# A change to a kernel

A Trainium2 kernel in Tile. Each change is traced through the code before it is run; then its result is given, and at the end why.

## The inputs

From the reference program:

~~~python
D_MODEL = 1024
BATCH = 1
SEQ = 2048
DEPTH = 1
HEAD_DIM = 64
A_HEADS = 6
A_WIDTH = A_HEADS * HEAD_DIM
DILATED_PATTERNS = ((128, 1), (512, 4), (2048, 16))
B_HEADS = 6
B_NOPE = 64
B_ROPE = 32
B_VDIM = 64
Q_RANK = 192
KV_RANK = 128
B_WIDTH = B_HEADS * B_VDIM
ROPE_THETA = 10000.0
QBLOCK = 128
C_GROUPS = 4
C_GROUP_DIM = 64
C_WIDTH = C_GROUPS * C_GROUP_DIM
CHUNK = 128
MIX_WIDTH = A_WIDTH + B_WIDTH + C_WIDTH
D_FF = 4 * D_MODEL
ALPHA = (2 * DEPTH) ** 0.25
BETA = (8 * DEPTH) ** -0.25
EPS = 1e-5
NEG_INF = -1e30
OFF_CQ = 3 * A_WIDTH
OFF_CKV = OFF_CQ + Q_RANK
OFF_KPE = OFF_CKV + KV_RANK
OFF_U = OFF_KPE + B_ROPE
OFF_V = OFF_U + C_WIDTH
P_IN = OFF_V + C_WIDTH
kernel_name = 'hybrid_dilated_mla_sgu_deepnorm_encoder'
_first_inputs = setup_inputs
_narrow_inputs = setup_inputs
~~~

The reference program's inputs, by name, type and shape:

~~~text
x: float32 [1, 2048, 1024]
w_in: float32 [1, 1024, 2016]
q_norm: float32 [1, 192]
w_q_up: float32 [1, 192, 576]
kv_norm: float32 [1, 128]
w_kv_up: float32 [1, 128, 768]
sgu_ln_g: float32 [1, 256]
sgu_ln_b: float32 [1, 256]
sgu_w: float32 [1, 4, 128, 128]
sgu_b: float32 [1, 4, 128]
mix_norm: float32 [1, 1024]
w_out: float32 [1, 1024, 1024]
ln1_g: float32 [1, 1024]
ln1_b: float32 [1, 1024]
w_ff1: float32 [1, 1024, 4096]
b_ff1: float32 [1, 4096]
w_ff2: float32 [1, 4096, 1024]
b_ff2: float32 [1, 1024]
ln2_g: float32 [1, 1024]
ln2_b: float32 [1, 1024]
~~~

## The kernel

This version passes the check below. Parts that the changes do not touch are left out, as marked.

~~~python
import math
from contextlib import ExitStack
import numpy as np
import concourse.bass as bass
import concourse.tile as tile
from concourse import mybir
from concourse._compat import with_exitstack
from concourse.masks import make_identity
F32 = mybir.dt.float32
F32R = mybir.dt.float32r
AF = mybir.ActivationFunctionType
ALU = mybir.AluOpType
AX = mybir.AxisListType
PSUM = bass.MemoryType.PSUM
DRAM = bass.MemoryType.DRAM
S = 2048
DM = 1024
DFF = 4096
P = 128
NH = 6
HD = 64
EPS = 1e-5
ALPHA = 2.0 ** 0.25
TB = 512
NB = S // TB
NT = S // P
KD = DM // P
SLOPES = [float(np.float32(2.0 ** (-8.0 * (i + 1) / NH))) for i in range(NH)]
# ... lines 29 to 35 stand in the diff
G_GAP = 3
G_STEP = 2
# ... lines 38 to 49 stand in the diff
@with_exitstack
def hybrid_layer(ctx: ExitStack, tc: tile.TileContext, a):
    nc = tc.nc
    act, dve, pool, pe, sp = nc.scalar, nc.vector, nc.gpsimd, nc.tensor, nc.sync
    def sbuf(es, name, side="left", bufs=1):
        return es.enter_context(tc.tile_pool(name=name, bufs=bufs, side=side, reuse_waits="tile"))
    cpool = sbuf(ctx, "const")
    sm = sbuf(ctx, "small", bufs=2)
    dpool = ctx.enter_context(tc.tile_pool(name="scratch", bufs=1, space=DRAM))
    ppool = ctx.enter_context(tc.tile_pool(name="psum", bufs=1, space=PSUM))
    BANKS = dict(st=3, mx=4, av=1)
    def bank(kind, nm, shape=(P, TB)):
        return ppool.tile(list(shape), F32, tag=kind, name=nm, bufs=BANKS[kind])
    ident = cpool.tile([P, P], F32, name="ident")
    make_identity(nc, ident)
    ones = cpool.tile([P, 2], F32, name="ones")
    pool.memset(ones, 1.0)
    mhalf = cpool.tile([P, 16], F32, name="mhalf")
    pool.memset(mhalf, -0.5)
    dt_ = lambda shape, nm: dpool.tile(shape, F32, name=nm)
    r_d = [dt_([2, TB], f"r_d{i}") for i in range(NB)]
    qa_d = [[dt_([P, S], f"qa_d{i}{x}") for x in "hl"] for i in range(3)]
    ka_d = [[dt_([P, S], f"ka_d{i}{x}") for x in "hl"] for i in range(3)]
    va_d = dt_([S, NH * HD], "va_d")
    qn_d = [dt_([P, S], f"qn_d{i}") for i in range(3)]
    kn_d = [dt_([P, S], f"kn_d{i}") for i in range(3)]
    qp_d = [dt_([P, S], f"qp_d{i}") for i in range(2)]
    kp_d = dt_([32, S], "kp_d")
    uv_d = [dt_([P, 4, TB], f"uv_d{i}") for i in range(NB)]
    vb_d = dt_([3, P, NT, P], "vb_d")
    y_d = [[dt_([P, TB], f"y_d{i}_{b}") for b in range(NB)] for i in range(8)]
    x1T_d = [dt_([P, KD, S // 2], f"x1T_d{i}") for i in range(2)]
    xb_d = [dt_([TB, DM], f"xb_d{i}") for i in range(NB)]
    hid_d = [[dt_([P, 4, TB], f"hid_d{i}_{j}") for j in range(NB)] for i in range(8)]
    def dma(out, in_):
        sp.dma_start(f(out) if out.dtype == F32R else out, f(in_) if in_.dtype == F32R else in_)
    def put(out, in_):
        act.dma_start(f(out) if out.dtype == F32R else out, f(in_) if in_.dtype == F32R else in_)
    def mm3(ps, wh, wl, xh, xl, first, last, reopen=False):
        pe.matmul(ps, wh, xh, start=first, stop=False, skip_group_check=reopen)
        pe.matmul(ps, wl, xh, start=False, stop=False, skip_group_check=reopen)
        pe.matmul(ps, wh, xl, start=False, stop=last, skip_group_check=reopen)
    def rstd(sp_pool, out, var, n, scale, tag):
        t = sp_pool.tile([P, 16], F32, tag=tag, name=tag)
        dve.tensor_scalar(t[:, :n], var, scale, EPS, ALU.mult, ALU.add)
        pool.tensor_tensor(out, t[:, :n], mhalf[:, :n], op=ALU.pow)
    def bcast(ap, n=P):
        return ap.to_broadcast([n, ap.shape[-1]])
    def load_x(pl, b, eng, bufs=1):
        xs = []
        for k in range(KD):
# ... lines 101 to 104 left out
            act.copy(xh, xr)
            eng.tensor_tensor(xl, xr, f(xh), op=ALU.subtract)
            xs.append((xh, xl))
        return xs
    def load_wf(pl, nm, src, tag, bufs, w=1024, two=False, raw=None):
        wr = (raw or pl).tile([P, 1024], F32, tag="wfr", name=f"wfr{nm}", bufs=2)
        if two:
            dma(wr[0:64, :w], src)
            dma(wr[64:128, :w], src)
# ... lines 114 to 120 left out
    def latent_columns():
        with ExitStack() as es:
# ... lines 123 to 154 left out
            def norm(b, craw):
                cn = [op.tile([P, 3, TB], F32R, tag=f"cn{x}", name=f"cn{x}{b}", bufs=1) for x in "hl"]
                for g, tiles in ((0, (0, 1)), (1, (2,))):
                    rb = op.tile([P, TB], F32, tag="rb", name=f"rb{b}{g}")
# ... lines 159 to 173 left out
            def spill(src, dst, nm):
                st = op.tile([P, TB], F32, tag="st", name=f"sp{nm}", bufs=4)
                act.copy(st, src)
                put(dst, st)
            def rotate(pe_, sw, rows, tb, dst, nm, cs):
                t1 = op.tile([P, TB], F32, tag="st", name=f"rt1{nm}", bufs=4)
                t2 = op.tile([P, TB], F32, tag="st", name=f"rt2{nm}", bufs=4)
# ... lines 181 to 184 left out
            def up_project(b, craw, cn, ws):
                w0, w1, w2 = ws
# ... lines 187 to 190 left out
                kr = op.tile([P, TB], F32, tag="st", name=f"kr{b}", bufs=4)
                dve.tensor_copy(kr[0:32], craw[64:96, 1])
                ks = op.tile([P, TB], F32, tag="st", name=f"ks{b}", bufs=4)
# ... lines 194 to 217 left out
                for t in range(4):
# ... lines 219 to 221 left out
                    st = op.tile([P, TB], F32, tag="st", name=f"spv{b}_{t}", bufs=4)
# ... lines 223 to 225 left out
            def gating_columns(b, xs, i):
# ... lines 227 to 232 left out
                st = op.tile([P, TB], F32, tag="st", name=f"tm{i}_{b}", bufs=4)
                act.copy(st, ps)
                yield
                pt = bank("mx", f"pt{i}_{b}", (P, 4, P))
# ... lines 237 to 241 left out
            ws = [load_wf(wp, "c0", a["wf"][0], "wc", 7)]
# ... lines 243 to 269 left out
    def projection():
        with ExitStack() as es:
# ... lines 272 to 284 left out
                wsr = op.tile([P, 4, P], F32, tag="st", name="wsr")
# ... lines 286 to 288 left out
            def token_major(ps, nm):
                st = op.tile([P, TB], F32, tag="st", name=f"tm{nm}")
                act.copy(st, ps)
                pt = bank("mx", f"pt{nm}", (P, 4, P))
# ... lines 293 to 295 left out
            def gate(b, UV):
                U, V = UV[:, :, 0:256], UV[:, :, 256:512]
# ... lines 298 to 307 left out
                for j in range(4):
                    dve.scalar_tensor_tensor(V[:, j], V[:, j], mv[:, j, 0:1], lng, ALU.subtract, ALU.mult)
                    dve.scalar_tensor_tensor(V[:, j], V[:, j], rv[:, j:j + 1], lnb, ALU.mult, ALU.add)
                    act.copy(vh[:, j], V[:, j])
                    yield
                for j in range(4):
                    pool.tensor_tensor(vl[:, j], V[:, j], f(vh[:, j]), op=ALU.subtract)
                    if j % 2:
                        yield
                for q in range(2):
                    ps = bank("mx", f"psc{b}_{q}", (P, 2, 4, 64))
                    for g2 in range(2):
                        g = 2 * q + g2
                        gs = slice(g * 64, (g + 1) * 64)
                        mm3(ps[:, g2], wsh[:, g], wsl[:, g], vh[:, :, gs], vl[:, :, gs], True, True)
                        dve.scalar_tensor_tensor(U[:, :, gs], ps[:, g2], bs[:, g:g + 1], U[:, :, gs], ALU.add, ALU.mult)
                    yield
                sc = op.tile([P, 4], F32, tag="sc", name=f"sc{b}")
                for j in range(4):
                    jk = op.tile([P, 256], F32, tag="jk", name=f"jk{b}_{j}", bufs=1)
                    dve.tensor_tensor_reduce(jk, U[:, j], U[:, j], 1.0, 0.0, ALU.mult, ALU.add, sc[:, j:j + 1])
                rc = op.tile([P, 4], F32, tag="rc", name=f"rc{b}")
                rstd(op, rc, sc, 4, 1.0 / 256, "rst")
                yield
                for j in range(4):
                    dve.tensor_scalar(U[:, j], U[:, j], rc[:, j:j + 1], None, ALU.mult)
                yield
                for ft in range(2):
                    pt = bank("mx", f"pst{b}_{ft}")
                    for j in range(4):
                        pe.transpose(pt[:, j * P:(j + 1) * P], U[:, j, ft * P:(ft + 1) * P], ident)
                    st = op.tile([P, TB], F32, tag="st", name=f"sty{b}_{ft}")
                    act.copy(st, pt)
                    put(y_d[6 + ft][b], st)
                    yield
            def gates():
                for b in range(NB):
                    UV = up.tile([P, 4, 512], F32, tag="UV", name=f"UV{b}")
                    dma(UV, uv_d[b])
                    for _ in range(G_GAP):
                        yield
                    yield from gate(b, UV)
            side = [gates()]
            def step_side():
                while side:
                    if next(side[0], 1) == 1:
                        side.pop(0)
                    else:
                        return
            for b in range(NB):
                tb = slice(b * TB, (b + 1) * TB)
                xs = load_x(xp, b, dve, 10)
                for i in range(4, 13):
                    w = load_wf(wp, f"{b}_{i}", a["wf"][3 + i], "w", 2)
                    if b == 0 and i == 4:
                        consts()
                    ps = bank("mx", f"psp{b}_{i}")
                    for k in range(KD):
                        kc = slice(k * P, (k + 1) * P)
                        mm3(ps, w[0][:, kc], w[1][:, kc], xs[k][0], xs[k][1], k == 0, k == KD - 1)
                        if k % G_STEP == 0:
                            step_side()
                        if k < KD - 1:
                            yield
                    if i < 10:
# ... lines 373 to 380 stand in the diff
                        hp = i - 10
                        pt = token_major(ps, f"{b}_{i}")
                        va = op.tile([P, 4, P], F32, tag="va", name=f"va{b}_{i}")
                        act.copy(va, pt)
                        dma(va_d[tb, hp * P:(hp + 1) * P].rearrange("(t p) c -> p t c", p=P), va)
                    yield
            while side:
                step_side()
    def latent(done):
        SC = 96.0 ** -0.5
        LAG = LLAG
        es, es0 = ExitStack(), ExitStack()
        qp = sbuf(es, "mq", "right", 3)
        ep = sbuf(es, "me", "right", ME)
        fp = sbuf(es, "mf", "right")
        kp = sbuf(es, "mk1", "right")
        k0 = sbuf(es0, "mk0", "right")
        dp = es.enter_context(tc.tile_pool(name="md", bufs=3, space=DRAM))
        sets = (k0, kp)
        K = [[sets[i].tile([97, S], F32R, name=f"K{x}{i}") for x in "HL"] for i in range(2)]
        VV = {}
        vraw = {}
        def split_k(t, rows, raw, c):
            act.copy(t[0][rows, c], raw[rows])
            dve.tensor_tensor(t[1][rows, c], raw[rows], f(t[0][rows, c]), op=ALU.subtract)
        def load_k(h, b):
            tb = slice(b * TB, (b + 1) * TB)
            raw = qp.tile([96, TB], F32, tag="raw", name=f"kr{h}_{b}", bufs=2)
            dma(raw[0:64], kn_d[h // 2][(h % 2) * 64:(h % 2) * 64 + 64, tb])
            rows = slice(0, 64)
            if h < 2:
                dma(raw[64:96], kp_d[:, tb])
                rows = slice(0, 96)
                if b == 0:
                    pool.memset(f(K[h][0][96:97]), 1.0)
            return lambda: split_k(K[h % 2], rows, raw, tb)
        def load_v(h, c):
            if c == 0:
                VV[h] = sets[h % 2].tile([P, NT, P], F32R, tag="VV", name=f"VV{h}")
            raw = qp.tile([P, 8, 64], F32, tag="vraw", name=f"vraw{h}_{c}", bufs=1)
            t = slice(8 * c, 8 * c + 8)
            dma(raw, vb_d[h // 2][:, t, (h % 2) * 64:(h % 2) * 64 + 64])
            def split():
                act.copy(VV[h][:, t, 0:64], raw)
                pool.tensor_tensor(VV[h][:, t, 64:128], raw, f(VV[h][:, t, 0:64]), op=ALU.subtract)
            return split
        def load_q(h, b):
            tb = slice(b * TB, (b + 1) * TB)
            s = dict(h=h, b=b)
            raw = qp.tile([96, TB], F32, tag="raw", name=f"qr{h}_{b}", bufs=2)
            dma(raw[0:64], qn_d[h // 2][(h % 2) * 64:(h % 2) * 64 + 64, tb])
            dma(raw[64:96], qp_d[h // 4][(h % 4) * 32:(h % 4) * 32 + 32, tb])
            for x in "HL":
                s["Q" + x] = qp.tile([97, TB], F32R, tag=f"Q{x}", name=f"Q{x}{h}_{b}")
            def split():
                act.copy(s["QH"][0:96], raw)
                dve.tensor_tensor(s["QL"][0:96], raw, f(s["QH"][0:96]), op=ALU.subtract)
            s["split"] = split
            s["m16"] = qp.tile([P, 4, 4], F32, tag="m16", name=f"m16{h}_{b}")
            s["c"] = 0
            return s
        def max_to(s, lim):
            kh = K[s["h"] % 2][0]
            while s["c"] < lim:
                c = s["c"]
                qt, kc = c // 4, c % 4
                ps = bank("mx", f"mx{s['h']}_{s['b']}_{c}")
                pe.matmul(ps, s["QH"][0:96, qt * P:(qt + 1) * P], kh[0:96, kc * TB:(kc + 1) * TB], start=True, stop=True)
                dve.tensor_reduce(s["m16"][:, qt, kc:kc + 1], ps, AX.X, ALU.max)
                s["c"] = c + 1
                if c == 15:
                    m4 = qp.tile([P, 4], F32R, tag="m4", name=f"m4{s['h']}_{s['b']}")
                    dve.tensor_reduce(m4, s["m16"], AX.X, ALU.max, negate=True)
                    mr = dp.tile([1, TB], F32, tag="mr", name=f"mr{s['h']}_{s['b']}")
                    dma(mr.rearrange("o (n p) -> (o p) n", p=P), f(m4))
                    dma(f(s["QH"][96:97, :]), mr)
        def score(s, kt):
            h, b = s["h"], s["b"]
            kk = slice(kt * P, (kt + 1) * P)
            kh, kl = K[h % 2]
            nm = f"{h}_{b}_{kt}"
            st = bank("st", f"st{nm}")
            pe.matmul(st, kl[0:96, kk], s["QH"][0:96], start=True, stop=False)
            pe.matmul(st, kh[0:96, kk], s["QL"][0:96], start=False, stop=False)
            pe.matmul(st, kh[0:97, kk], s["QH"][0:97], start=False, stop=True)
            pr = ep.tile([P, TB], F32, tag="pr", name=f"pr{nm}")
            ph = ep.tile([P, TB], F32R, tag="ph", name=f"ph{nm}")
            pl = ep.tile([P, TB], F32R, tag="pl", name=f"pl{nm}")
            act.activation(pr, st, AF.Exp, scale=SC)
            act.activation(ph, st, AF.Exp, scale=SC)
            pool.tensor_tensor(pl, pr, f(ph), op=ALU.subtract)
            if kt == 0:
                s["pr"] = pr
            else:
                if kt == 1:
                    s["ac"] = fp.tile([P, TB], F32, tag="ac", name=f"ac{nm}", bufs=2)
                eng = pool if "dilated" in done and kt % 16 in AC_POOL else dve
                eng.tensor_tensor(s["ac"], s["pr"] if kt == 1 else s["ac"], pr, op=ALU.add)
            return s, kt, ph, pl
        def value(s, kt, ph, pl):
            h, b = s["h"], s["b"]
            if kt == 0:
                s["av"] = bank("av", f"av{h}_{b}")
            pe.matmul(s["av"], VV[h][:, kt], ph, start=(kt == 0), stop=False)
            pe.matmul(s["av"], VV[h][:, kt], pl, start=False, stop=(kt == NT - 1))
            if kt == NT - 1:
                finish(s)
        due = []
        def finish(s):
            h, b = s["h"], s["b"]
            nm = f"{h}_{b}"
            a1 = fp.tile([64, TB], F32, tag="a1", name=f"a1{nm}")
            act.copy(a1, s["av"][64:128])
            y = fp.tile([64, TB], F32, tag="y", name=f"y{nm}", bufs=2)
            dve.tensor_tensor(y, s["av"][0:64], a1, op=ALU.add)
            rc = fp.tile([P, 4], F32, tag="rc", name=f"rc{nm}")
            rb = fp.tile([64, TB], F32, tag="rbc", name=f"rbc{nm}")
            def den():
                dn = bank("mx", f"dn{nm}")
                for j in range(4):
                    pe.matmul(dn[:, j:j + 1], s["ac"][:, j * P:(j + 1) * P], ones[:, 0:1], start=True, stop=True)
                dve.reciprocal(rc, dn[:, 0:4])
                rd = dp.tile([1, TB], F32, tag="rd", name=f"rd{nm}")
                dma(rd.rearrange("o (n p) -> (o p) n", p=P), rc)
                dma(rb, bcast(rd, 64))
            def store():
                pool.tensor_tensor(y, y, rb, op=ALU.mult)
                r0 = (h % 2) * 64
                dma(y_d[3 + h // 2][b][r0:r0 + 64], y)
                done.add((h, b))
            due.append([2, den])
            due.append([6, store])
        def tick():
            for e in due:
                e[0] -= 1
            while due and due[0][0] <= 0:
                due.pop(0)[1]()
# ... lines 518 to 521 left out
        yield
# ... lines 523 to 525 left out
        for b in range(1, NB):
            yield
            ks[b]()
            max_to(ahead[0], 1) if b == 1 else None
            if b == 1:
                ks.append(load_k(0, 3))
                ahead[1] = load_q(*steps[1])
        yield
        ahead[1]["split"]()
        for c in range(2):
            vfn = load_v(0, c)
            max_to(ahead[0], 8 + 8 * c)
            yield
            vfn()
            yield
        queue = []
        for i, (h, b) in enumerate(steps):
            cur = ahead.pop(i)
            nxt = None
            for kt in range(NT):
                if (h, b, kt) == (NH - 1, 0, LAG + 1):
                    es0.close()
                    done.add("keys")
                queue.append(score(cur, kt))
                if i == 0:
                    max_to(ahead[1], min(16, (kt + 1) * 2))
                if kt == 0 and i + 2 < len(steps):
                    nxt = ahead[i + 2] = load_q(*steps[i + 2])
                if kt == 2 and nxt is not None:
                    nxt["split"]()
                if b < 2 and h + 1 < NH:
# ... lines 557 to 561 left out
                        vfn = load_v(h + 1, b)
                    if kt == 15:
                        vfn()
                if nxt is not None and kt >= 3:
                    max_to(nxt, min(16, ((kt - 2) * 16 + 12) // 13))
                if len(queue) > LAG:
                    value(*queue.pop(0))
                tick()
                yield
        for e in queue:
            value(*e)
            tick()
        while due:
            tick()
            yield
        es.close()
    def dilated():
        es = ExitStack()
        qp = sbuf(es, "aq", bufs=2)
        ep = sbuf(es, "ae", bufs=3)
        fp = sbuf(es, "af")
# ... lines 583 to 831 stand in the diff
        es.close()
    def mixers():
        stg = a.get("stages", "cpldof")
        done = set()
        A = latent(done) if "l" in stg else None
        if A is None:
            done.update([(NH - 1, b) for b in range(NB)] + ["keys"])
        fillers = []
        if "p" in stg:
            fillers.append((projection(), RATE_P))
        if "d" in stg:
            fillers.append((dilated(), RATE_D))
        if "o" in stg:
            fillers.append((out_projection(done), RATE_O))
        ffn = feed_forward(done) if "f" in stg else None
        if "o" not in stg:
            done.add("half")
        acc = 0.0
        early = ffn is not None
        while A is not None or fillers:
            if early and A is None and "half" in done:
                next(ffn)
                early = False
            if A is not None and next(A, 1) == 1:
                A = None
            acc = min(acc + (fillers[0][1] if A is not None and fillers else 1.0), 4.0)
            while fillers and acc >= 1.0:
                acc -= 1.0
                if next(fillers[0][0], 1) == 1:
                    fillers.pop(0)
                    done.discard("dilated")
                if fillers and fillers[0][1] == RATE_D:
                    done.add("dilated")
        for _ in ffn or ():
            pass
    def layer_norm(t, sums, g, b, nm, junk, store, eng, stats=None, mul=None):
# ... lines 868 to 871 left out
        def mean():
            if stats is not None:
                dve.bn_aggr(vs, stats)
                dve.tensor_scalar(nm_, vs[:, 0:1], -1.0, 0.0, ALU.mult, ALU.add)
                return
            dve.tensor_scalar(nm_, sums[:, 0:1], sums[:, 1:2], -1.0 / DM, ALU.add, ALU.mult)
            for n in range(2):
                act.activation(junk(f"lj{nm}{n}"), t[n], AF.Square, bias=nm_, accum_out=vs[:, n:n + 1])
        def scale():
            if stats is not None:
                rstd(sm, r, vs[:, 1:2], 1, 1.0, "lrs")
            else:
                v = sm.tile([P, 1], F32, tag="lw", name=f"lw{nm}")
                dve.tensor_tensor(v, vs[:, 0:1], vs[:, 1:2], op=ALU.add)
                rstd(sm, r, v, 1, 1.0 / DM, "lrs")
            dve.tensor_tensor(nr, nm_, r, op=ALU.mult)
        def apply():
            dve.scalar_tensor_tensor(t[0], t[0], nm_, g[0], ALU.add, ALU.mult)
            act.activation(t[1], t[1], AF.Identity, bias=nr, scale=r)
            dve.scalar_tensor_tensor(t[0], t[0], r, b[0], ALU.mult, ALU.add)
            (mul or pool).tensor_tensor(t[1], t[1], g[1], op=ALU.mult)
            eng.tensor_tensor(t[1], t[1], b[1], op=ALU.add)
            store()
        return [mean, scale, apply]
    def out_projection(done):
        OB = 256
# ... lines 898 to 900 left out
        hp = sbuf(es, "oh")
        yp = sbuf(es, "oy")
        wp = sbuf(es, "ow")
        dp = es.enter_context(tc.tile_pool(name="od", bufs=2, space=DRAM))
        mix = yp.tile([P, 8], F32, name="mix")
        dma(mix, a["mixT"])
        def page(pl, tag, nm, bufs, dt=F32, w=TB):
# ... lines 908 to 910 left out
        def rows(src, nm):
# ... lines 912 to 928 left out
        def raws(ob):
            b, c0 = ob // 2, (ob % 2) * OB
# ... lines 931 to 948 left out
            rd = dp.tile([2, OB], F32, tag="rd", name=f"ord{ob}")
            rb = page(yp, "rb", f"orb{ob}", 2)
# ... lines 951 to 954 left out
        def operand(ob, k):
            yr, rb, ys = blocks[ob]
# ... lines 957 to 964 left out
        due = []
        def tick():
            for e in due:
                e[0] -= 1
            while due and due[0][0] <= 0:
                due.pop(0)[1]()
        def store(ob, t, xt):
            row = ob * OB + t * P
            for q in range(2):
                pt = bank("mx", f"pt{row}_{q}")
                for j in range(4):
                    pe.transpose(pt[:, j * P:(j + 1) * P], xt[q][:, j * P:(j + 1) * P], ident)
                st = ht(f"xT{row}_{q}")
                act.copy(st, pt)
                r0 = row % 1024
                dma(x1T_d[row // 1024][:, 4 * q:4 * q + 4, r0:r0 + P], st.rearrange("p (k c) -> p k c", c=P))
            for n in range(2):
                dve.scalar_tensor_tensor(xt[n], xt[n], ALPHA, bff2[n], ALU.mult, ALU.add)
                dma(xb_d[row // TB][row % TB:row % TB + P, n * TB:(n + 1) * TB], xt[n])
            if row + P == S // 2:
                done.add("half")
# ... lines 986 to 1008 left out
        for ob in range(NO):
# ... lines 1010 to 1014 left out
            for t in range(2):
                row = ob * OB + t * P
                xt = []
                sums = sm.tile([P, 2], F32, tag="sums", name=f"sums{row}", bufs=4)
# ... lines 1019 to 1044 left out
    def feed_forward(done):
        with ExitStack() as es:
            pr = sbuf(es, "fr", "right")
# ... lines 1048 to 1052 left out
            def parts(kind, raw, nm, eng):
# ... lines 1054 to 1057 left out
            def combine(kind, x, y, op, nm, eng):
                t = page(kind, nm)
                eng.tensor_tensor(t, x, y, op=op)
                return t
# ... lines 1062 to 1120 left out
            def hidden_round(hf, c, big, bf1):
                nm = f"{hf}_{c}"
                A, acc = {}, {}
                W, prep = left(A, "wc", f"W{nm}", (2, 4))
# ... lines 1125 to 1139 left out
                bias = [bf1[:, 2 * c + j:2 * c + j + 1] for j in range(2)]
                def store(j, b, u):
                    ft = 2 * c + j
                    dma(hid_d[ft // 4][2 * hf + b][:, ft % 4], u)
# ... lines 1144 to 1175 left out
            def second_rounds():
                acc, late, gb = {}, [], {}
# ... lines 1178 to 1183 left out
            def second_round(c, g, big, acc, late, gb):
# ... lines 1185 to 1187 left out
                H, prep = left(A, "wc", f"H{nm}", (3, 7, 2, 4), {2: "ht", 4: "ht"})
# ... lines 1189 to 1203 left out
                def load():
# ... lines 1205 to 1207 left out
                    if g == 0:
                        for k, b in ((0, 0), (0, 1), (1, 1), (1, 0)):
                            r0 = (4 * c + 2 * k) * P
# ... lines 1211 to 1216 left out
                def run(p, bk):
                    for i in range(2):
# ... lines 1219 to 1238 left out
                                sums[m] = sm.tile([P, 2], F32, tag="sums", name=f"fs{m}", bufs=4)
                            dve.scalar_tensor_tensor(t, ps, 1.0, t, ALU.mult, ALU.add, accum_out=sums[m][:, n:n + 1])
                        if p == ((3 if j == 0 else 4) if end and g == 3 else 2 if j == 0 else 4):
                            def store(m=m):
                                for n in range(2):
                                    dma(a["out"][m * P:(m + 1) * P, n * TB:(n + 1) * TB], acc[m, n])
# ... lines 1245 to 1288 left out
        for t, src in s(locals()):
# ... lines 1290 to 1295 left out
        for t, dst in s(locals()):
# ... lines 1297 to 1316 left out
    inv = np.float32(10000.0) ** (-np.arange(0, 32, 2, dtype=np.float32) / np.float32(32))
    ang = (np.arange(S, dtype=np.float32)[:, None] * inv[None, :]).astype(np.float64)
    co, si = np.cos(ang).astype(np.float32).T, np.sin(ang).astype(np.float32).T
    off = np.abs(np.arange(256)[None, :] - 64 - np.arange(P)[:, None]).astype(np.float32)
    off = np.where(off <= 64, off, np.float32(BIG)).astype(np.float32)
    row = lambda k: n[k].reshape(1, -1)
# ... lines 1323 to 1328 left out
        w1=c(n["w_ff1"][0].reshape(KD, P, DFF // P, P).transpose(2, 1, 0, 3).reshape(DFF // P, P, KD * P)), b_ff1T=c(n["b_ff1"][0].reshape(DFF // P, P).T),
# ... lines 1330 to 1345 left out
~~~

## The check

Each version is built for the chip and then run in the instruction-level simulator with its race detector on. The run must end, and the outputs must be finite and agree with the reference within bounds. A version can fail by a data race, a semaphore race, a deadlock, NaN or inf, wrong values, a read of memory that it has not written, or a refusal by the build. The simulator fills memory that was never written with NaN and refuses most reads of bytes that still belong to an earlier tile. Tile gives a tile its slot at its first write; tiles of one tag take their slots in the order in which the code first writes them, while other ready work may be reordered; a deadlock over slots is found when the kernel is built. The race detector takes semaphore waits and drains, with what follows from them, as order. Queue order serves between TensorE's matmuls and transposes, except in the row-tile case below; on another engine it does not order a compute instruction's write after an earlier compute instruction's read, whatever the distance. It also counts as data races, when nothing orders them, two engines on one PSUM bank and 32-partition quadrant, reads included; two matmuls from different row tiles of one tiling mode into one bank and quadrant; and two Pool instructions in which different Q7 cores both read or both write the same 16 partitions, the cores being counted from each operand's start partition. A wait on an engine's compute instruction covers its earlier compute instructions. Most reads of SBUF or PSUM bytes last written under another tensor's name are refused, padding included.

## Change 1, to the kernel above

~~~diff
--- before.py
+++ after.py
@@ -29,7 +29,6 @@
 DILS = (1, 4, 16)
 BIG = 1e30
 OFFX = 60
-RB = 2
 ME = 3
 LLAG = 3
 U_STEP = 2
@@ -38,12 +37,16 @@
 RATE_P = 2.0
 RATE_D = 0.8
 RATE_O = 2.5
-D_WAIT = 14
-D_LAG = 2
-D_GAP = 0
-D_PREP = 0
-D_MAX = 4
-D_MRATE = 1.9
+D_WAIT = 2
+D_L1 = 1
+D_L2 = 2
+D_TT = 3
+D_PT = 2
+D_BT = "mx"
+D_CP = (1, 3)
+D_EV = ()
+D_BACK = 8
+D_NEXT = 9
 AC_POOL = ()
 def f(ap):
     return ap.bitcast(F32)
@@ -373,8 +376,12 @@
                         d = qa_d[i - 4] if i < 7 else ka_d[i - 7]
                         sh = op.tile([P, TB], F32R, tag="sh", name=f"sh{i}_{b}")
                         sl = op.tile([P, TB], F32R, tag="sl", name=f"sl{i}_{b}")
-                        act.copy(sh, ps)
-                        dve.tensor_tensor(sl, ps, f(sh), op=ALU.subtract)
+                        if i < 7:
+                            act.activation(sh, ps, AF.Copy, scale=-0.125)
+                            dve.scalar_tensor_tensor(sl, ps, -0.125, f(sh), ALU.mult, ALU.subtract)
+                        else:
+                            act.copy(sh, ps)
+                            dve.tensor_tensor(sl, ps, f(sh), op=ALU.subtract)
                         dma(d[0][:, tb], sh)
                         dma(d[1][:, tb], sl)
                     else:
@@ -583,249 +590,249 @@
         dp = es.enter_context(tc.tile_pool(name="ad", bufs=2, space=DRAM))
         D = fp.tile([P, 256], F32, name="D")
         dma(D, a["dist"])
-        KB = fp.tile([65, S], F32R, name="KB")
-        pool.memset(f(KB[64:65]), 1.0)
+        V = [fp.tile([P, d, NT // d + (d < 16), HD], F32, name=f"v{i}") for i, d in enumerate(DILS)]
+        for v, n in ((V[0], NT), (V[1], NT // 4)):
+            pool.memset(v[64:128, :, 0], 0.0)
+            pool.memset(v[0:64, :, n], 0.0)
+        def tok(ap, d, r, i0, n):
+            if d == 1:
+                return ap[:, i0:i0 + n]
+            return ap[:, r + i0 * d:r + (i0 + n - 1) * d + 1:d]
+        units = []
+        last = S // P - 1
+        for n in list(range(1, last, 2)) + [last]:
+            units.append((0, [(0, n), (0, (n + 1) % (last + 1))]))
+        for r in range(4):
+            units += [(1, [(r, 1), (r, 2)]), (1, [(r, 3), (r, 0)])]
+        for r in range(0, 16, 4):
+            units.append((2, [(r + i, 0) for i in range(4)]))
+        NU = len(units)
+        GROUP = 8
+        def window(p, r, n):
+            L = S // DILS[p]
+            w0, w1 = max(0, n * P - 64), min(L, n * P + 192)
+            return w0, w1 - w0, w0 - (n * P - 64)
+        plan, groups = [], []
+        for p, tl in units:
+            if not groups or len(groups[-1][1]) == GROUP or groups[-1][0] != p:
+                groups.append((p, []))
+            c, out = 0, []
+            for r, n in tl:
+                win = window(p, r, n)
+                out.append((r, n, c, win))
+                groups[-1][1].append((r, n))
+                c += win[1]
+            plan.append((p, out, c, len(groups) - 1))
+        lastu = {e[3]: u for u, e in enumerate(plan)}
+        def slot(p, g, r, n):
+            if p == 0:
+                ns = sorted(t[1] for t in groups[g][1])
+                return ns.index(n)
+            if p == 1:
+                return 2 * n + r % 2
+            return r % 8
         def prep(h):
             hp, o = h // 2, (h % 2) * 64
             rows = slice(o, o + 64)
-            s = dict(h=h)
-            QA = qp.tile([P, S], F32R, tag="QA", name=f"QA{h}")
-            QB = qp.tile([65, S], F32R, tag="QB", name=f"QB{h}")
-            KA = qp.tile([P, S], F32R, tag="KA", name=f"KA{h}")
-            s.update(QA=QA, QB=QB, KA=KA, KB=KB, V=[], bias=[])
+            s = dict(h=h, bias={})
+            QA = s["QA"] = qp.tile([P, S], F32R, tag="QA", name=f"QA{h}")
+            KA = s["KA"] = qp.tile([P, S], F32R, tag="KA", name=f"KA{h}")
+            QL = s["QL"] = qp.tile([64, S], F32R, tag="QL", name=f"QL{h}")
             def load(c):
                 cs_ = slice(c * 1024, (c + 1) * 1024)
                 dma(QA[0:64, cs_], qa_d[hp][0][rows, cs_])
                 dma(KA[0:64, cs_], ka_d[hp][0][rows, cs_])
                 dma(QA[64:128, cs_], qa_d[hp][0][rows, cs_])
                 dma(KA[64:128, cs_], ka_d[hp][1][rows, cs_])
-                dma(QB[0:64, cs_], qa_d[hp][1][rows, cs_])
+                dma(QL[:, cs_], qa_d[hp][1][rows, cs_])
             s["parts"] = [lambda: load(0), lambda: load(1)]
-            def rest():
-                for p, d in enumerate(DILS):
-                    bt = qp.tile([P, 256], F32, tag=f"bias{p}", name=f"bias{h}_{p}")
-                    act.activation(bt, D, AF.Copy, scale=-8.0 * SLOPES[h] * d)
-                    s["bias"].append(bt)
-            s["parts"].insert(0, rest)
-            def values(p):
-                d = DILS[p]
-                v = qp.tile([P, d, NT // d, 66], F32, tag=f"v{p}", name=f"v{h}_{p}", bufs=1)
-                src = va_d[:, h * HD:(h + 1) * HD].rearrange("(n p r) c -> p r n c", r=d, p=P)
-                pool.memset(v[:, :, :, 64:65], 1.0)
-                for r in range(d if d == 4 else 1):
-                    if d == 16:
-                        dma(v[:, :, 0, 0:64], src[:, :, 0])
-                    else:
-                        dma(v[:, r, :, 0:64], src[:, r])
-                s["V"].append(v.rearrange("p r n c -> p (r n) c")[:, :, 0:65])
-            s["values"] = values
-            s["mc"] = qp.tile([P, 3, 16], F32, tag="mc", name=f"mc{h}")
-            s["u"] = 0
             return s
-        def tok(ap, d, r, i0, n):
-            if d == 1:
-                return ap[:, i0:i0 + n]
-            return ap[:, r + i0 * d:r + (i0 + n - 1) * d + 1:d]
-        def tiles(p):
-            d = DILS[p]
-            L = S // d
-            out = []
+        def values(s, p):
+            h, d = s["h"], DILS[p]
+            bt = s["bias"][p] = fp.tile([P, 256], F32, tag=f"bias{p}", name=f"bias{h}_{p}")
+            act.activation(bt, D, AF.Copy, scale=SLOPES[h] * d)
+            v = V[p]
+            src = va_d[:, h * HD:(h + 1) * HD]
+            if p == 2:
+                dma(v[:, :, 0], src.rearrange("(p r) c -> p r c", r=d))
+                return
+            e = 64 * d
+            mid = src[e:S - e].rearrange("(m p r) c -> p r m c", r=d, p=P)
+            n = NT // d
             for r in range(d):
-                for n in range(L // P):
-                    w0, w1 = max(0, n * P - 64), min(L, n * P + 192)
-                    out.append((r, n, w0, w1 - w0, w0 - (n * P - 64)))
-            return out
-        units = []
-        for p in range(3):
-            ts_ = tiles(p)
-            g = 4 if p == 2 else 2
-            for u in range(0, len(ts_), g):
-                units.append((p, ts_[u:u + g], u))
-        NU = len(units)
-        def max_to(s, lim):
-            while s["u"] < lim:
-                u = s["u"]
-                p, tl, base = units[u]
-                d = DILS[p]
-                ps = bank("mx", f"amx{s['h']}_{u}")
-                pitch = TB // len(tl)
-                for j, (r, n, w0, w, o) in enumerate(tl):
-                    pe.matmul(ps[:, j * pitch:j * pitch + w], tok(s["QA"][0:64], d, r, n * P, P),
-                              tok(s["KA"][0:64], d, r, w0, w), start=True, stop=True)
-                for j, (r, n, w0, w, o) in enumerate(tl):
-                    col = {0: n, 1: n * 4 + r, 2: r}[p]
-                    jk = ep.tile([P, 256], F32, tag="jk", name=f"jk{s['h']}_{u}_{j}", bufs=1)
-                    dve.tensor_tensor_reduce(jk[:, :w], ps[:, j * pitch:j * pitch + w], s["bias"][p][:, o:o + w],
-                                             1.0, -3e38, ALU.add, ALU.max, s["mc"][:, p, col:col + 1])
-                s["u"] = u + 1
-                if s["u"] == NU:
-                    max_done(s)
-        def max_done(s):
+                dma(v[:, r, 1:n], mid[:, r])
+            dma(v[64:128, :, n], src[0:e].rearrange("(p r) c -> p r c", r=d))
+            dma(v[0:64, :, 0], src[S - e:S].rearrange("(p r) c -> p r c", r=d))
+        def score(s, u):
+            p, tl, width, g = plan[u]
+            d, h = DILS[p], s["h"]
+            nm = f"{h}_{u}"
+            if g not in s["o"]:
+                if p < 2:
+                    s["o"][g] = ep.tile([P, GROUP, 66], F32, tag="o", name=f"ao{h}_{g}")
+                else:
+                    if "C" not in s:
+                        collect(s)
+                    s["o"][g] = s["C"][:, 2, GROUP * (g % 2):GROUP * (g % 2) + GROUP]
+            o = s["o"][g]
+            st = bank("st", f"ast{nm}")
+            for r, n, c, (w0, w, off) in tl:
+                q = tok(s["QA"], d, r, n * P, P)
+                ql = tok(s["QL"], d, r, n * P, P)
+                pe.matmul(st[:, c:c + w], q, tok(s["KA"], d, r, w0, w), start=True, stop=False)
+                pe.matmul(st[:, c:c + w], ql, tok(s["KA"][0:64], d, r, w0, w), start=False, stop=True)
+            tt = ep.tile([P, TB], F32, tag="tt", name=f"tt{nm}", bufs=D_TT)
+            for r, n, c, (w0, w, off) in tl:
+                k = slot(p, g, r, n)
+                dve.tensor_tensor_reduce(tt[:, c:c + w], st[:, c:c + w], s["bias"][p][:, off:off + w],
+                                         1.0, 3e38, ALU.add, ALU.min, o[:, k, 64:65])
+            for r, n, c, (w0, w, off) in tl:
+                k = slot(p, g, r, n)
+                act.activation(tt[:, c:c + w], tt[:, c:c + w], AF.Exp, scale=-1.0, bias=o[:, k, 64:65], accum_out=o[:, k, 65:66])
+            return tt
+        def turn(s, u, tt):
+            p, tl, width, g = plan[u]
+            nm = f"{s['h']}_{u}"
+            ps = bank(D_BT, f"atp{nm}")
+            for c in range(0, width, P):
+                pe.transpose(ps[:, c:c + P], tt[:, c:c + P], ident)
+            pt = ep.tile([P, TB], F32, tag="pt", name=f"apt{nm}", bufs=D_PT)
+            if u % 4 in D_CP:
+                dve.tensor_copy(pt[:, :width], ps[:, :width])
+            else:
+                act.copy(pt[:, :width], ps[:, :width])
+            return pt
+        def value(s, u, pt):
+            p, tl, width, g = plan[u]
             h = s["h"]
-            md = dp.tile([3, S], F32, tag="md", name=f"md{h}")
-            dma(md[0:1].rearrange("o (n p) -> (o p) n", p=P), s["mc"][:, 0])
-            dma(md[1:2].rearrange("o (n p r) -> (o p) n r", p=P, r=4), s["mc"][:, 1].rearrange("p (n r) -> p n r", r=4))
-            dma(md[2:3].rearrange("o (p r) -> (o p) r", p=P), s["mc"][:, 2])
-            m3 = qp.tile([P, 3, 16], F32, tag="m3", name=f"m3{h}")
-            dma(m3, md.rearrange("t (p r) -> p t r", p=P))
-            mm = qp.tile([P, 16], F32R, tag="mm", name=f"mm{h}")
-            def row():
-                dve.tensor_reduce(mm, m3.rearrange("p t r -> p r t"), AX.X, ALU.max, negate=True)
-                mr = dp.tile([1, S], F32, tag="mr", name=f"amr{h}")
-                dma(mr.rearrange("o (p r) -> (o p) r", p=P), f(mm))
-                dma(f(s["QB"][64:65, :]), mr)
-            due.append([2, row])
+            if g not in s["av"]:
+                s["av"][g] = bank("mx", f"aav{h}_{g}", (P, GROUP, HD))
+            av = s["av"][g]
+            v = V[p]
+            for j, (r, n, c, (w0, w, off)) in enumerate(tl):
+                k = slot(p, g, r, n)
+                if p == 2:
+                    pe.matmul(av[:, k], pt[:, c:c + P], v[:, r, 0], start=True, stop=True)
+                    continue
+                if w == 256:
+                    parts = [(c, n), (c + P, n + 1)]
+                elif j == 0:
+                    parts = [(0, n), (P, 0)]
+                else:
+                    parts = [(P, NT // DILS[p]), (2 * P, 1)]
+                for i, (cc, m) in enumerate(parts):
+                    pe.matmul(av[:, k], pt[:, cc:cc + P], v[:, r, m], start=i == 0, stop=i == 1)
+            if lastu[g] != u:
+                return
+            o = s["o"][g]
+            if g % 2 in D_EV:
+                dve.tensor_copy(o[:, :, 0:HD], av)
+            else:
+                act.copy(o[:, :, 0:HD], av)
+            if p == 0:
+                ns = sorted(t[1] for t in groups[g][1])
+                dst = s["od"][0].rearrange("(n p) c -> p n c", p=P)
+                k = 0
+                while k < GROUP:
+                    e = k + 1
+                    while e < GROUP and ns[e] == ns[e - 1] + 1:
+                        e += 1
+                    dma(dst[:, ns[k]:ns[k] + e - k], o[:, k:e])
+                    k = e
+            elif p == 1:
+                r0 = min(t[0] for t in groups[g][1])
+                dst = s["od"][1].rearrange("(n p r) c -> p n r c", p=P, r=4)
+                dma(dst[:, :, r0:r0 + 2], o.rearrange("p (n r) c -> p n r c", r=2))
+                if r0 == 2:
+                    due.append([1, lambda: fetch(s)])
+            elif u == NU - 1:
+                combine(s)
+        def collect(s):
+            s["C"] = fp.tile([P, 3, 16, 66], F32, tag="C", name=f"aC{s['h']}")
+        def fetch(s):
+            if "C" not in s:
+                collect(s)
+            for p in range(2):
+                dma(s["C"][:, p], s["od"][p].rearrange("(p r) c -> p r c", r=16))
         due = []
         def tick():
             for e in due:
                 e[0] -= 1
             while due and due[0][0] <= 0:
                 due.pop(0)[1]()
-        def av_parts(p, tl):
-            out = []
-            for j, (r, n, w0, w, o) in enumerate(tl):
-                if p == 0:
-                    a0 = w0
-                    while a0 < w0 + w:
-                        bk = (a0 + 64) // TB
-                        a1 = min(w0 + w, (bk + 1) * TB - 64)
-                        out.append((bk, a0 - (bk * TB - 64), j, a0 - w0, a1 - a0))
-                        a0 = a1
-                elif p == 1:
-                    out.append((r, w0, j, 0, w))
-                else:
-                    out.append((r // 4, (r % 4) * P, j, 0, w))
-            return out
-        sched = []
-        for u, (p, tl, base) in enumerate(units):
-            for part in av_parts(p, tl):
-                sched.append((u, p) + part)
-        first, last = {}, {}
-        for i, e in enumerate(sched):
-            first.setdefault((e[1], e[2]), i)
-            last[(e[1], e[2])] = i
-        def score(s, u):
-            p, tl, base = units[u]
-            d = DILS[p]
-            h = s["h"]
-            pitch = TB // len(tl)
-            nm = f"{h}_{u}"
-            st = bank("st", f"ast{nm}")
-            for j, (r, n, w0, w, o) in enumerate(tl):
-                cs_ = slice(j * pitch, j * pitch + w)
-                pe.matmul(st[:, cs_], tok(s["KA"], d, r, n * P, P), tok(s["QA"], d, r, w0, w), start=True, stop=False)
-                pe.matmul(st[:, cs_], tok(s["KB"], d, r, n * P, P), tok(s["QB"], d, r, w0, w), start=False, stop=True)
-            tt = ep.tile([P, TB], F32, tag="tt", name=f"tt{nm}", bufs=2)
-            pr = ep.tile([P, TB], F32, tag="pr", name=f"apr{nm}", bufs=D_LAG + 1)
-            b = s["bias"][p]
-            ws = [e[3] for e in tl]
-            if p == 2:
-                rng = [(0, TB)]
-                dve.tensor_tensor(tt.rearrange("p (j w) -> p j w", w=P), st.rearrange("p (j w) -> p j w", w=P),
-                                  b[:, None, 64:192].to_broadcast([P, 4, P]), op=ALU.add)
-            elif ws == [256, 256]:
-                rng = [(0, TB)]
-                dve.tensor_tensor(tt.rearrange("p (j w) -> p j w", w=256), st.rearrange("p (j w) -> p j w", w=256),
-                                  b[:, None, :].to_broadcast([P, 2, 256]), op=ALU.add)
-            else:
-                rng = []
-                for j, (r, n, w0, w, o) in enumerate(tl):
-                    rng.append((j * pitch, j * pitch + w))
-                    dve.tensor_tensor(tt[:, j * pitch:j * pitch + w], st[:, j * pitch:j * pitch + w], b[:, o:o + w], op=ALU.add)
-                if ws[0] == 256:
-                    rng = [(0, pitch + ws[1])]
-            for x0, x1 in rng:
-                act.activation(pr[:, x0:x1], tt[:, x0:x1], AF.Exp, scale=0.125)
-            return pr
-        def value(s, u, pr):
-            h = s["h"]
-            for i, (uu, p, bk, c0, j, x0, w) in enumerate(sched):
-                if uu != u:
-                    continue
-                key = (p, bk)
-                pitch = TB // len(units[u][1])
-                if first[key] == i:
-                    s[key] = bank("mx", f"aav{h}_{p}_{bk}", (66, TB))
-                pe.matmul(s[key][0:65, c0:c0 + w], s["V"][p][:, units[u][2] + j], pr[:, j * pitch + x0:j * pitch + x0 + w],
-                          start=(first[key] == i), stop=(last[key] == i), skip_group_check=True)
-                if last[key] == i:
-                    src, acc = s[key], s["acc"]
-                    if p == 0:
-                        t0 = max(0, bk * TB - 64)
-                        t1 = min(S, bk * TB + 448)
-                        act.copy(acc[:, t0:t1], src[0:65, t0 - (bk * TB - 64):t1 - (bk * TB - 64)])
-                        continue
-                    if p == 1:
-                        dst = tok(acc, 4, bk, 0, 512)
-                        src = src[0:65]
-                    else:
-                        dst = acc.rearrange("p (i r) -> p r i", r=16)[:, 4 * bk:4 * bk + 4, :]
-                        src = src[0:65].rearrange("p (r i) -> p r i", r=4)
-                    dve.tensor_tensor(dst, src, dst, op=ALU.add)
-        def finish(s):
-            h, acc = s["h"], s["acc"]
-            dd = dp.tile([1, S], F32, tag="dd", name=f"dd{h}")
-            dma(dd, acc[64:65, :])
-            dc = fp.tile([P, 16], F32, tag="dc", name=f"dc{h}")
-            dma(dc, dd.rearrange("o (p r) -> (o p) r", p=P))
-            rc = fp.tile([P, 16], F32, tag="rc", name=f"arc{h}")
-            rd = dp.tile([1, S], F32, tag="rd", name=f"ard{h}")
-            def inv():
-                dve.reciprocal(rc, dc)
-                dma(rd.rearrange("o (p r) -> (o p) r", p=P), rc)
-            def store(q):
-                rb = ep.tile([64, TB], F32, tag="rb", name=f"arb{h}_{q}", bufs=RB)
-                qs = slice(q * TB, (q + 1) * TB)
-                dma(rb, bcast(rd[:, qs], 64))
-                dve.tensor_tensor(acc[0:64, qs], acc[0:64, qs], rb, op=ALU.mult)
+        out = {}
+        def combine(s):
+            h, C = s["h"], s["C"]
+            M = fp.tile([P, 16], F32, tag="M", name=f"aM{h}")
+            W = fp.tile([P, 3, 16], F32, tag="W", name=f"aW{h}")
+            E = fp.tile([P, 3, 16], F32, tag="E", name=f"aE{h}")
+            R = fp.tile([P, 16], F32, tag="R", name=f"aR{h}")
+            Y = fp.tile([P, 16, HD], F32, tag="Y", name=f"aY{h}")
+            over = lambda t: t.rearrange("p t r -> p r t")
+            three = lambda t: t[:, None, :].to_broadcast([P, 3, 16])
+            def weights():
+                nm = C[:, :, :, 64]
+                dve.tensor_reduce(M, over(nm), AX.X, ALU.min)
+                dve.tensor_tensor(W, three(M), nm, op=ALU.subtract)
+                act.activation(W, W, AF.Exp)
+                dve.tensor_tensor(E, W, C[:, :, :, 65], op=ALU.mult)
+                dve.tensor_reduce(R, over(E), AX.X, ALU.add)
+                dve.reciprocal(R, R)
+                dve.tensor_tensor(W, W, three(R), op=ALU.mult)
+            def scale(p):
+                pool.tensor_tensor(C[:, p, :, 0:HD], C[:, p, :, 0:HD], W[:, p, :].unsqueeze(2).to_broadcast([P, 16, HD]), op=ALU.mult)
+            def add(o, x, y):
+                pool.tensor_tensor(o, x, y, op=ALU.add)
+            def back(g):
+                if h % 2 == 0 and g == 0:
+                    out["yt"] = fp.tile([P, S], F32, tag="yt", name=f"ayt{h}")
+                ps = bank("mx", f"ay{h}_{g}", (P, 4, P))
+                y2 = Y.rearrange("p (r two) c -> p r (two c)", two=2)
+                for i in range(4):
+                    pe.transpose(ps[:, i], y2[:, 4 * g + i], ident)
                 r0 = (h % 2) * 64
-                dma(y_d[h // 2][q][r0:r0 + 64], acc[0:64, qs])
-            due.append([2, inv])
-            for q in range(4):
-                due.append([4 + q, lambda q=q: store(q)])
-        cur = prep(0)
-        for e in cur["parts"]:
+                dst = out["yt"][r0:r0 + 64].rearrange("p (i r) -> p r i", r=16)
+                for x in range(2):
+                    act.copy(dst[:, 8 * g + x:8 * g + 8:2], ps[64 * x:64 * x + 64])
+                if h % 2 and g:
+                    for b in range(NB):
+                        dma(y_d[h // 2][b], out["yt"][:, b * TB:(b + 1) * TB])
+            half = lambda p: C[:, p, :, 0:HD]
+            due.extend([[1, weights], [2, lambda: scale(0)], [2, lambda: scale(1)], [3, lambda: add(half(0), half(0), half(1))],
+                        [4, lambda: scale(2)], [4, lambda: add(Y, half(0), half(2))], [D_BACK, lambda: back(0)], [D_BACK + 1, lambda: back(1)]])
+        heads = {0: prep(0)}
+        for e in heads[0]["parts"]:
             e()
             yield
-        for u in range(0, NU, 2):
-            max_to(cur, u + 2)
+        heads[0]["parts"] = []
+        for _ in range(D_WAIT):
             yield
-        for _ in range(D_WAIT):
+        seq = [(h, u) for h in range(NH) for u in range(NU)]
+        turned, valued = [], []
+        for i in range(len(seq) + D_L2):
+            if i < len(seq):
+                h, u = seq[i]
+                s = heads[h]
+                if u == 0:
+                    s.update(o={}, av={}, od=[dp.tile([S, 66], F32, tag=f"od{p}", name=f"aod{h}_{p}") for p in range(2)])
+                    if h == 0:
+                        values(s, 0)
+                if u in (0, 8):
+                    values(s, u // 8 + 1)
+                if u == D_NEXT and h + 1 < NH:
+                    heads[h + 1] = prep(h + 1)
+                if u > D_NEXT and h + 1 < NH and heads[h + 1]["parts"]:
+                    heads[h + 1]["parts"].pop(0)()
+                if u == 16 and h + 1 < NH:
+                    values(heads[h + 1], 0)
+                turned.append((s, u, score(s, u)))
+            if i >= D_L1 and turned:
+                s, u, t = turned.pop(0)
+                valued.append((s, u, turn(s, u, t)))
+            if i >= D_L2 and valued:
+                value(*valued.pop(0))
             tick()
             yield
-        for h in range(NH):
-            nxt = None
-            for c in range(2):
-                dma(KB[0:64, c * 1024:(c + 1) * 1024], cur["KA"][0:64, c * 1024:(c + 1) * 1024])
-            if h:
-                for _ in range(D_GAP):
-                    tick()
-                    yield
-            cur["acc"] = fp.tile([65, S], F32, tag="acc", name=f"acc{h}", bufs=2)
-            pend = []
-            for u in range(NU):
-                p = units[u][0]
-                if len(cur["V"]) <= p:
-                    cur["values"](p)
-                if u == D_PREP and h + 1 < NH:
-                    nxt = prep(h + 1)
-                pend.append((u, score(cur, u)))
-                if nxt is not None:
-                    if nxt["parts"]:
-                        nxt["parts"].pop(0)()
-                    elif u >= D_MAX:
-                        max_to(nxt, min(NU, int((u - D_MAX + 1) * D_MRATE)))
-                if len(pend) > D_LAG:
-                    e = pend.pop(0)
-                    value(cur, *e)
-                tick()
-                yield
-            for e in pend:
-                value(cur, *e)
-            if nxt is not None:
-                max_to(nxt, NU)
-            finish(cur)
-            cur = nxt
         while due:
             tick()
             yield
~~~

### Trace

1. Diff, hunk by hunk.
- Constants: `RB`, `D_LAG`, `D_GAP`, `D_PREP`, `D_MAX`, `D_MRATE` go; `D_L1=1`, `D_L2=2`, `D_TT=3`, `D_PT=2`, `D_BT="mx"`, `D_CP=(1,3)`, `D_EV=()`, `D_BACK=8`, `D_NEXT=9` come.
- `projection`: q is stored scaled by -0.125, split into high and low.
- `dilated`: `KB`, `QB`, `mc` and the max pass go. Scores are query-major, with a row min, exp, transposes on PE, values in shared tiles `V[0..2]`, output through DRAM `od`, and `combine` with back-transposes into `yt`.

2. Scaling. `act.activation(sh, ps, AF.Copy, scale=-0.125)` then `dve.scalar_tensor_tensor(sl, ps, -0.125, f(sh), ALU.mult, ALU.subtract)` gives low = -0.125q - high. The bias is +slope·d·dist, with BIG·slope·d for masked positions. So st + bias = -(logit). The min of that is the negated maximum. Exp(-1·tt + min) = exp(logit - max). The sign is right, with bias the [P,1] column 64. `accum_out` gives column 65, the denominator. ScalarE reads and writes `tt` in place with equal access patterns, which is harmless.

3. Units. last = 15. `range(1, 15, 2)` gives 1,3,...,13, then 15: eight units (n, n+1), the last being (15, 0). Then 4·2 = 8 units for p=1 and 4 for p=2; NU = 20. Widths: n=1..14 have 256; n=15: w0=1856, w1=2048, w=192, off 0; n=0: w0=0, w1=192, off 64. Unit 7: c=0 for n=15, c=192 for n=0, width 384. p=1, L=512: (r,1),(r,2) are 256 each; (r,3): 320..512 = 192; (r,0): 192. p=2, L=128: w0=0, w1=128, off=64, four tiles, width 512. All fit one bank.

4. Groups of 8 by `len == GROUP`. p=0: units 0-3 hold n=1..8, units 4-7 hold n=9..15,0. p=1: units 8-11 hold r=0,1, all n; 12-15 r=2,3. p=2: units 16-17 r=0..7, 18-19 r=8..15. So g=0..5. Could a group overflow past 8 in mid-unit? Each unit adds 2 or 4, dividing 8, so none does. Slots: g=1 ns=[0,9,...,15], index 0..7. p=1: 2n+r%2, n 0..3, 0..7. p=2: r%8, and C slice GROUP*(g%2): g=4 gives 0, g=5 gives 8. Good.

5. Edge tile values. For w=256 at c, keys run n*128-64 to n*128+192. V chunk m holds tokens m*128-64..m*128+63: `mid = src[e:S-e]` starts at 64d, m=0 goes to v index 1. Count (S-2e)/(128d) = NT/d-1, index 1..n-1. Chunk n and chunk n+1 match n*128-64 and n*128+64. For n=14, chunks 14 and 15 exist.

6. Unit 7 in detail. n=15, columns 0..191: keys 1856..2047. `parts = [(0, n), (P, 0)]`: transposed columns 0..127 are keys 1856..1983 = chunk 15. Columns 128..255 hold 64 keys 1984..2047 and then the first 64 of tile n=0, keys 0..63. Multiplied by v index 0: rows 0..63 come from `dma(v[0:64, :, 0], src[S - e:S]...)`, tokens 1984..2047, rows 64..127 zeros from `pool.memset(v[64:128, :, 0], 0.0)`. But those columns sit on the query partition: the transposed block's column q mixes n=15 query q for rows 0..63 and n=0 query q for rows 64..127, the latter killed by zero. Correct. For n=0: `(P, NT//d)`: index 16: rows 0..63 zero, rows 64..127 tokens 0..63; then (256, 1): columns 256..383 = keys 64..191, chunk 1. Correct. p=1 gives n=3 `(0, 3)` and index 4, then 1; same. Shape `NT // d + (d < 16)`: 17, 5, 1. Fits.

7. Memory of V. Memsets cover v[0] rows 64-127 at index 0 and rows 0-63 at index 16; the loads `v[64:128, :, n]` and `v[0:64, :, 0]` never touch them. `NT // 4` = 4 for V[1], right. A memset starts at partition 64 over 64 partitions: legal. p=2: `v[:, :, 0]` is [128,16,64]; src (p r) with r=16: fine. Edge source for d=4: `src[0:256]` (p r) p=64: token 4p+r at row 64+p, fine. DMA ordering of V reuse: `values(heads[h+1], 0)` at u==16 rewrites V[0] after value of unit 7 was emitted (i=9), fine. values(s,1) at u=0 writes V[1] while value for the previous head's units 18,19 is still pending; those use V[2], unaffected. values(s,2) at u=8 rewrites V[2] after previous head's value(19) at u=1. V[1] last read by unit 15. At u=0 that is past. For h=0, values(s,0), values(s,1) run at u=0.

8. Bias tags. `bias{p}` in `fp` with bufs=1: p=0 of head h+1 written at u=16, last read at u=7. p=1 written at u=0, last read u=15 of the previous head. p=2 written at u=8, last read u=19. Each is emitted after the last reader; no slot cycle.

9. Does the `s["bias"]` of `heads[h+1]` exist at u=16? `prep(h+1)` is called at u=9, before. Parts pop at u=10, 11. Head 0's parts are emptied. Good.

10. `qp` bufs=2 for QA, KA, QL: 8 KiB each, 48 KiB; formerly QA, QB, KA and V copies took more. `fp`: V = 4352+5120+4096 B, C = 3·16·66·4 = 12672, Y 4096, yt 8192, small bits: about 42 KiB. Before: KB 8, acc 16. `ep`: bufs=3 default, `o` 3·2112, tt 6, pt 4 KiB. Old `qp`: QA, QB, KA 48 KiB, v about 12.4 KiB, biases 6 KiB. New total about 48+42+3+16 = 109; old about 48+12.4+6+24+1 plus ep (jk 1, tt 4, pr 6, rb 4) = 107. Growth is small, yet needs bytes on both sides. New fp: D 1024, V 13568, bias 3072, C 12672, M 64, W 192, E 192, R 64, Y 4096, yt 8192 = 43136. New ep: 6336+6144+4096 = 16576. New sum 49152+43136+16576 = 108864. Old qp: 49152+6144+12672+mc/m3/mm 896 = 68864; fp: 1024+8192+16384+128 = 25728; ep 15360; sum 109952. The new version is smaller, so space closes.

11. PSUM. `mx` has 4 banks and `st` 3. Live mx: `aav` (open over 4 units), `atp`, latent's mx, dn, `ay`. First writes follow code order: aav opened at value, released by the copy at lastu. Between, each `atp` is evacuated at once. Latent mx tiles likewise. At most one aav is open: g at its last unit copies before the next opens. No cycle. `av[:, k]` with start on k within one bank: slot k's start clears bits of the whole bank while others are complete; each group runs start to stop consecutively, so nothing partial is lost. The score groups per tile also run start/stop consecutively.

12. Row tiles: QA with K=128 and QL with K=64 at partition 0, both into one bank. A K=64 operand at partition 0 selects a smaller row tile than K=128. The race rule names different row tiles of one tiling mode; here the mode itself differs and only one 64-row tile (start 0) is used, since both `QL` and `KA[0:64]` begin at partition 0. In TensorE queue order the later write accumulates. Mathematically qh·kh + qh·kl + ql·kh, as wanted.

13. Collecting. Value(u) is emitted at u+2: unit 15 at trip 17, appending fetch with count 1, run by that trip's tick. `C` was made by score(16) at trip 16. Unit 19 falls at trip 21, starting `combine`; its dues end at trip 29 or 30, before the next head's `C` at trip 36. `due` stays sorted: 1,2,2,3,4,4,8,9. The final trips, 120 and 121, flush units 118 and 119, and `while due` drains.

14. DRAM layouts. g=0 writes ns 1..8 in one DMA; g=1 writes slot 0 to n=0, then slots 1..7 to 9..15. p=1: token (n·128+p)·4+r against slot 2n+r%2: `"p (n r) c"` with r=2 agrees. Fetch reads token 16p+r. All 66 columns are written: 0..63 by the copy, 64 by the min, 65 by accum. Nothing is NaN.

15. Combine. nm = -max_p; M = min; W = exp(M - nm) = exp(max_p - max). E sums the denominators, and W/R scales the numerators. `add(half(0)...)` at 3, `Y` at 4 after scale(2). Correct.

16. Back. y2 block 4g+i carries r=8g+2i+x on partitions 64x+c. `dst[:, 8g+x:8g+8:2]` picks four values of r for x=0 and x=1, matching. Rows r0 hold the head; both halves are filled before the odd head's DMA into `y_d[h // 2]`. `yt` is created for even heads only, after the previous pair's store in code order.

17. Engine rules. Pool operands (`C`, `W`, `Y`, memsets) all lie in SBUF. The min/exp read one PSUM input each. The memset at partition 64 shares no bytes with other Pool writes of `V` under its name. A use of `RB` in an omitted line cannot be seen.

18. Weighing. No fault was found. The riskiest new access is the mixed block of unit 7, closed by `pool.memset(v[64:128, :, 0], 0.0)` and its partner. Residual doubt lies in the K=64/K=128 mix in one bank and in builder acceptance of the min reduction. The forecast is a pass.

Verdict before the run: it passes the check (chance of passing: 80 in 100).

### Result

The version passed the check.

## Why change 1 passed

A near version failed with a data race:

~~~text
PsumBankConflict: PSUM bank conflict (core 0): PE WRITE(aav0_1_7004) and the earlier PE WRITE(aav0_1_7004) both use PSUM bank 2, partitions 0-31, and nothing orders them: the earlier instruction is PE instruction #3048 and engine PE is only synchronized with PE instructions through #3029. PSUM collision: two Tensor Engine matmuls from different row tiles (stationary operands at SBUF partitions 0 and 64, tiling mode 64x128) write the same PSUM bank quadrant (partitions 0-127 and 0-127) without ordering. The PE array runs different row tiles of one tiling mode concurrently; on trn2 this is NRT error 1004 (PSUM_COLLISION) at 4 or more fp32 columns per matmul and silently wrong sums at 1-2 colum [cut]
~~~

From that version to this one (the hunks that bear on the fault; 3 others are left out):

~~~diff
--- before.py
+++ after.py
@@ -591,4 +591,8 @@
         D = fp.tile([P, 256], F32, name="D")
         dma(D, a["dist"])
+        V = [fp.tile([P, d, NT // d + (d < 16), HD], F32, name=f"v{i}") for i, d in enumerate(DILS)]
+        for v, n in ((V[0], NT), (V[1], NT // 4)):
+            pool.memset(v[64:128, :, 0], 0.0)
+            pool.memset(v[0:64, :, n], 0.0)
         def tok(ap, d, r, i0, n):
             if d == 1:
@@ -655,7 +659,8 @@
             e = 64 * d
             mid = src[e:S - e].rearrange("(m p r) c -> p r m c", r=d, p=P)
+            n = NT // d
             for r in range(d):
-                dma(v[:, r, 1:], mid[:, r])
-            dma(v[64:128, :, 0], src[0:e].rearrange("(p r) c -> p r c", r=d))
+                dma(v[:, r, 1:n], mid[:, r])
+            dma(v[64:128, :, n], src[0:e].rearrange("(p r) c -> p r c", r=d))
             dma(v[0:64, :, 0], src[S - e:S].rearrange("(p r) c -> p r c", r=d))
         def score(s, u):
@@ -711,11 +716,11 @@
                     continue
                 if w == 256:
-                    parts = [(slice(0, P), c, n), (slice(0, P), c + P, n + 1)]
+                    parts = [(c, n), (c + P, n + 1)]
                 elif j == 0:
-                    parts = [(slice(0, P), 0, n), (slice(0, 64), P, 0)]
+                    parts = [(0, n), (P, 0)]
                 else:
-                    parts = [(slice(64, P), P, 0), (slice(0, P), 2 * P, 1)]
-                for i, (rows, cc, m) in enumerate(parts):
-                    pe.matmul(av[:, k], pt[rows, cc:cc + P], v[rows, r, m], start=i == 0, stop=i == 1)
+                    parts = [(P, NT // DILS[p]), (2 * P, 1)]
+                for i, (cc, m) in enumerate(parts):
+                    pe.matmul(av[:, k], pt[:, cc:cc + P], v[:, r, m], start=i == 0, stop=i == 1)
             if lastu[g] != u:
                 return
~~~

The easiest place to break was the wrap block of unit 7, where transposed columns `P` to `2 * P` hold the last 64 keys of tile n=15 and the first 64 of tile n=0.

The near version multiplied it in halves: `(slice(0, 64), P, 0)` for one tile, `(slice(64, P), P, 0)` for the next. Their stationary operands start at partitions 0 and 64, the 64x128 row tiles that the message names, and both write `aav0_1`, one bank. `aav0_1` is head 0, group 1, which contains unit 7; the pair is likely its second matmul for n=15 and its first for n=0.

Here the value matmuls of the first two patterns take `pt[:, cc:cc + P]` against `v[:, r, m]`, and those of the third `pt[:, c:c + P]` against `v[:, r, 0]`; all span 128 rows, so queue order serves. The foreign half is cancelled by zeros: `pool.memset(v[64:128, :, 0], 0.0)` and `pool.memset(v[0:64, :, n], 0.0)`. `V` is allocated once, and the loads `v[:, r, 1:n]`, `v[64:128, :, n]` and `v[0:64, :, 0]` leave the zeros alone for all heads. The rule comes from the message; the PSUM page of the Trainium skill likewise reports an error when different row tiles of one tiling mode write one bank and quadrant without ordering.

On a chip. No chip run of this version is shown, and a pass in the simulator leaves that open.

The trace in hindsight. The forecast was right. Step 6 decided it for values: both zero halves and every chunk index recount correctly. It never says that full-row operands avoid the row-tile race; step 12 applies that rule only to scores.

False, none affecting the outcome:
- Step 10, "48+42+3+16 = 109": the 42 already holds the bias; its own byte sum, 108864, is about 106.3 KiB. "Growth is small" is false too: by its own byte sums the total shrinks.
- Step 11, "open over 4 units": groups 4 and 5 span two units each.
- Step 13, "trip 29 or 30": the last due runs at trip 29.
- Step 15, "E sums the denominators": `E` holds the weighted denominators, and `R` sums them.
- Step 17, "The min/exp read one PSUM input each": only the min reads PSUM (`st`); the exp reads `tt`, in SBUF.

Step 17's "shares no bytes" does not meet the Pool rule, which counts cores from each start partition; the run closes that, for the checker. The run also settles the K=64 and K=128 mix and the min reduction.

To carry over. When two half-height matmuls into one PSUM bank are replaced by full-height ones, check that every stationary operand spans all rows, and that the padded halves are zeroed and never overwritten by later loads.
